# A change to a kernel

A Trainium2 kernel in raw Bass. Each change is traced through the code before it is run; then its result is given, and at the end why.

## The inputs

From the reference program:

~~~python
D_MODEL = 2048
BATCH = 1
SEQ = 256
DEPTH = 1
CHUNK = 64
HG_HEADS = 8
HG_DK = 128
HG_DV = 128
HG_WIDTH = HG_HEADS * HG_DV
AT_HEADS = 16
AT_DH = 64
AT_WIDTH = AT_HEADS * AT_DH
LEFT_CHUNKS = 8
BAND = (LEFT_CHUNKS + 1) * CHUNK
REL_CLIP = 256
N_REL = 2 * REL_CLIP + 1
D_FF = 4 * D_MODEL
N_BRANCH = 2
EPS = 1e-6
D_IN = 4 * HG_WIDTH + 3 * AT_WIDTH + N_BRANCH * D_MODEL
SPLIT_POINTS = (HG_WIDTH, 2 * HG_WIDTH, 3 * HG_WIDTH, 4 * HG_WIDTH,
                4 * HG_WIDTH + AT_WIDTH, 4 * HG_WIDTH + 2 * AT_WIDTH, 4 * HG_WIDTH + 3 * AT_WIDTH)
GRID_W = 64
GM_GROUPS = 8
GM_HEAD = 128
GM_WIDTH = GM_GROUPS * GM_HEAD
CHUNK_2 = 128
NA_HEADS = 16
NA_HEAD_DIM = 64
NA_WIDTH = NA_HEADS * NA_HEAD_DIM
NA_KR = 8
NA_KC = 16
IN_COLS = 2 * GM_WIDTH + 3 * NA_WIDTH + N_BRANCH * D_MODEL
D_FF_2 = 5504
CONV_W = 3
RMS_EPS = 1e-6
LN_EPS = 1e-5
NEG_INF = -1e30
_drawn_inputs = setup_inputs
def setup_inputs(seed=0):
    out = dict(first_inputs(seed))
    for name, value in second_inputs(seed + 1).items():
        if name != "x":
            out[name + "_2"] = value
    return out
def setup_inputs(seed=0):
    import zlib
    import numpy as np
    out = dict(_drawn_inputs(seed))
    spreads = {}
    factors = {'hg_norm_w': 6.794,
     'rel_bias': 5.947,
     'norm_mix_w': 4.459,
     'gm_ln_b_2': 8.0,
     'conv_b_2': 8.0,
     'norm_mlp_w': 8.0}
    for name, (base, spread) in spreads.items():
        noise = np.random.default_rng([zlib.crc32(name.encode()), seed]).standard_normal(out[name].shape)
        drawn = base * np.exp(spread * noise) if base else spread * noise
        out[name] = __import__('jax').numpy.asarray(drawn.astype(out[name].dtype))
    for name, factor in factors.items():
        out[name] = (out[name] * factor).astype(out[name].dtype)
    return out
~~~

## The kernel

This version passes the check below. Parts that the changes do not touch are left out, as marked.

~~~python
from contextlib import ExitStack
import concourse.bass as bass
import numpy as np
from concourse import mybir
F32 = mybir.dt.float32
F32R = mybir.dt.float32r
BF16 = mybir.dt.bfloat16
ALU = mybir.AluOpType
ACT = mybir.ActivationFunctionType
AX_X = mybir.AxisListType.X
ds = bass.ds
P = 128
T = 256
NT = T // P
D = 2048
KD = D // P
HEADS = 8
WIDTH = HEADS * P
# ... lines 19 to 30 left out
SLOTS = 5
LEAD = 4
# ... lines 33 to 38 stand in the diff
class Phase:
    def __init__(self, name, before, iters, blocks, tiles, crosses, shapes=None):
        self.name, self.iters, self.blocks, self.tiles, self.crosses = name, iters, blocks, tiles, crosses
# ... lines 42 to 50 left out
    def block(self, i, b):
        return self.base + self.blocks * i + b
    def tile(self, i, t):
        return self.tbase + self.tiles * i + t
    def cross(self, i, c):
        return self.cbase + self.crosses * i + c
    def slot(self, i, b):
        return self.block(i, b) % SLOTS
# ... lines 59 to 61 left out
        kt, cols = self.shapes.get(b, (KB, P))
# ... lines 63 to 66 left out
    def __init__(self, kind, group, t, value=0, half=0):
        self.kind, self.group, self.t, self.value, self.half = kind, group, t, value, half
# ... lines 69 to 87 left out
FFN = ffn_steps()
# ... lines 89 to 92 left out
def down_units(step):
    nk = FF2 % KB if step.group < 0 else KB
# ... lines 95 to 107 stand in the diff
    out, before = {}, None
    for name, iters, blocks, tiles, crosses, shapes in plan:
        before = out[name] = Phase(name, before, iters, blocks, tiles, crosses, shapes)
    return out
class Link:
    def __init__(self, eng, sem):
        self.eng, self.sem, self.k = eng, sem, 0
    def __call__(self, ins):
        self.k += 1
        ins.then_inc(self.sem, 1)
# ... lines 118 to 121 left out
):
    ph = phases()
    last_phase = ph["ffn2last"]
    with ExitStack() as ctx:
        def sb(name, shape, dt=F32):
            return ctx.enter_context(nc.sbuf_tensor(name, shape, dt))
        def psum(name):
            return ctx.enter_context(nc.psum_tensor(name, [P, 512], F32))
        def sem(name):
            return ctx.enter_context(nc.semaphore(name))
        w_raw = [sb(f"w_raw{s}", [P, BLOCK]) for s in range(SLOTS)]
        w_hi = [sb(f"w_hi{s}", [P, BLOCK], F32R) for s in range(SLOTS)]
        w_lo = [sb(f"w_lo{s}", [P, BLOCK], F32R) for s in range(SLOTS)]
        hT = sb("hT", [P, KD, T])
        XU = sb("XU", [P, KD, 2 * T], F32R)
        XY = sb("XY", [P, KD, 2 * T], F32R)
        G = sb("G", [P, 2 * KD, T])
        Gf = G[:, :, :].rearrange("p a t -> p (a t)")
        U = G[:, 0:KD, :]
        squares = G[:, KD:2 * KD, :]
        masks = sb("masks", [P, 2 * LEVELS + 1, P], BF16)
        ident = sb("ident", [P, P])
        ones = sb("ones", [P, P])
        cols = sb("cols", [P, P])
        convc = sb("convc", [P, 4, 2 * FF2])
        small = sb("small", [P, 64])
        HS = sb("HS", [P, 4, 4, P])
        work = sb("work", [P, 9, T + 2])
        cross = sb("cross", [P, 2, T])
        rs = sb("rs", [P, T])
# ... lines 152 to 162 left out
        acc = [psum("acc0"), psum("acc1")]
        acc_first = psum("acc_first")
        psE, psA, psT, psS, psX = (psum(n) for n in ("psE", "psA", "psT", "psS", "psX"))
        C_MIX1, C_MLP1, C_FIN1, C_MIX2, C_FFN2, C_FIN2, C_LB, C_LNG, C_LNB = 0, 16, 32, 48, 64, 80, 96, 112, 120
# ... lines 167 to 169 left out
        mix_rs, mix_ln = small[:, 24:27], small[:, 28:31]
        tok_r1, tok_ln, tok_ms, tok_rs = (small[:, 40 + 2 * n:42 + 2 * n] for n in range(4))
# ... lines 172 to 174 left out
        def head_value(kind, i):
            if i == HEADS - 1:
                return (v_nat, av_nat)[kind][:, :, :]
            return G[:, KD + 2 * i + kind, :].rearrange("p (a n) -> p a n", a=NT)
        def near_value(i):
# ... lines 180 to 187 stand in the diff
            return work[:, n, 0:T]
        KQ = HS[:, 0, :, :].rearrange("p a t -> p (a t)")
# ... lines 190 to 194 left out
        def score_columns(a, x):
            near = P if x == 1 else T
# ... lines 197 to 201 left out
        four_banks = [acc[0], acc[1], psT, psX]
# ... lines 203 to 212 left out
        def token_part(a, c):
            return Gf[:, a * D + c * CHUNK:a * D + (c + 1) * CHUNK]
        def on_last_chunk(name, step):
# ... lines 216 to 226 stand in the diff
            return (i * 2 + group) * KB + (0 if name.startswith("ffn1") else FF2 % KB)
        def ring_half(group, n):
            return group % 2 * KB + n
        landed = [sem(f"landed{s}") for s in range(SLOTS)]
        hi_done, lo_ready, w_used = sem("hi_done"), sem("lo_ready"), sem("w_used")
        acc_free, cross_ready = sem("acc_free"), sem("cross_ready")
# ... lines 233 to 241 left out
        def S(name):
            if name not in names:
                names[name] = sem(name)
            return names[name]
        TILE_CREDIT = 2
        block = ctx.enter_context(nc.Block())
        @block.sync
        def _(sp):
# ... lines 250 to 258 left out
            def load_x(q):
                sp.dma_start(hT[:, 2 * q:2 * q + 2, :], x_t[:, 2 * q:2 * q + 2, :]).then_inc(x_in[q], 16)
            def side(name, i, b):
                if name == "heads1" and b == 4:
                    offset = i * (2 * N_REL) + 1
                    sp.wait_ge(S("scores_read1"), i * 2)
                    sp.dma_start(bias[:, :, :], bass.AP(tensor=rel_bias.tensor, offset=offset,
                                                        ap=[[1, P], [N_REL, 2], [1, NREL_COLS]])).then_inc(S("bias1_in"), 16)
                if name == "ffn1last" and b == 0:
                    sp.dma_start(HS[:, 0:2, :, :].rearrange("p a b c -> p (a b c)"), w_s_t).then_inc(S("ws_in"), 16)
# ... lines 269 to 279 stand in the diff
                    sp.wait_ge(S("scores_read2"), i * 2)
# ... lines 281 to 303 left out
        def _(pe):
            def products(p, i, b, bank, X, k0, first, last, nk=KB, col=0, width=P, operand=None, ks=None, used=1):
                s = p.slot(i, b)
                hi = w_hi[s][:, 0:nk * width].rearrange("p (k n) -> p k n", k=nk)
                lo = w_lo[s][:, 0:nk * width].rearrange("p (k n) -> p k n", k=nk)
                ks = range(nk) if ks is None else ks
                if col == 0 and ks[0] == 0:
                    pe.wait_ge(lo_ready, p.block(i, b) - RAW + 1)
                def high(k):
                    return nc.tensor.matmul(bank[:, :], hi[:, k, col:col + P], X[:, k0 + k, :],
                                            start=first and k == 0, stop=last and k == nk - 1 and k % 2 == 1,
                                            skip_group_check=True)
                def low(k):
                    return nc.tensor.matmul(bank[:, 0:T], lo[:, k, col:col + P], X[:, k0 + k, 0:T],
                                            start=False, stop=last and k == nk - 1 and k % 2 == 0, skip_group_check=True)
                for k in ks:
                    if operand is not None:
                        pe.wait_ge(*operand(k0 + k))
                    if k % 2 == 0:
                        high(k)
                        done = low(k)
                    else:
                        low(k)
                        done = high(k)
                if col + P == width and used:
                    done.then_inc(w_used, used)
            def value_products(p, b, X, banks, ready, turn=False):
# ... lines 331 to 335 left out
                for k in range(2):
                    pe.wait_ge(*ready(k0 + k))
                    if turn:
                        pe.wait_ge(S("x_turned"), (k0 + k) // 4 + 1)
                    for a in range(NT):
                        bank, first, last = banks[a], k0 + k == 0, k0 + k == KD - 1
                        x_hi, x_lo = (X[:, k0 + k, T * n + a * P:T * n + (a + 1) * P] for n in range(2))
                        if a and turn:
                            x_hi, x_lo = XY[:, k0 + k, 0:P], XY[:, k0 + k, P:T]
                        nc.tensor.matmul(bank[:, :], x_hi, hi[:, k, :], start=first, stop=False, skip_group_check=True)
# ... lines 346 to 351 stand in the diff
                    pe.wait_ge(u_ready, 2 * b + k + 1)
                    for a in range(NT):
                        done = nc.tensor.matmul(banks[a][:, :], U[:, 2 * b + k, a * P:(a + 1) * P],
                                                w_raw[b][:, k * CHUNK:(k + 1) * CHUNK],
                                                start=b + k == 0, stop=False, skip_group_check=True)
                done.then_inc(w_used, 1)
            def token_sums(n, col):
                for a in range(NT):
                    done = nc.tensor.matmul(psT[:, col + a:col + a + 1], sqacc[:, n, a * P:(a + 1) * P], ones[:, 0:1],
                                            start=True, stop=True)
                return done
            def one_by_one(s, base):
                return lambda k: (s, base + k + 1)
            def bank_free(p, i, t):
                pe.wait_ge(acc_free, p.tile(i, t) - 1 + TILE_CREDIT)
# ... lines 367 to 370 left out
            for b in range(p.blocks):
# ... lines 372 to 378 left out
                if b == 9:
                    pe.wait_ge(S("sq_first"), 2)
                    token_sums(0, 0)
                    nc.tensor.matmul(psT[:, NT:NT + 1], sqacc[:, 1, 0:P], ones[:, 0:1], start=True, stop=True).then_inc(S("tok_sum"), 1)
# ... lines 383 to 396 stand in the diff
                def job(i):
                    pe.wait_ge(S("kq_ready"), (LEVELS + 1) * i + n + 1)
# ... lines 399 to 401 left out
                    done = nc.tensor.matmul(bank[:, 0:P], HS[:, 3, 0, :], hs_view(P, [[2 * z, nb], [P + z, 2], [1, z]]), start=True, stop=True)
                    if n == 0:
                        for a in range(NT):
                            done = nc.tensor.matmul(bank[:, (a + 1) * P:(a + 2) * P], HS[:, 0, 3 * a, :], HS[:, 2, a, :],
# ... lines 406 to 460 left out
            after1 = {
# ... lines 462 to 470 left out
                16: [scan_out, prob_transposes(1)],
# ... lines 472 to 506 stand in the diff
                two = p.name.startswith("ffn2")
                back = 1 if p.name.endswith("first") and t < (2 if two else 4) else 2 if two else 3
                pe.wait_ge(acc_free, p.tile(i, t) - back + TILE_CREDIT)
            def ffn(name, i, X, A, ready, operand=None, sums=0):
                p, tile, waited = ph[name], 0, set()
# ... lines 512 to 574 left out
            def mix(i):
# ... lines 576 to 584 left out
                done.then_inc(S("mix_full"), 1)
            after2 = {
# ... lines 587 to 589 left out
                13: [attend(2)],
# ... lines 591 to 597 stand in the diff
            for i in range(ph["ffn2"].iters):
                ffn("ffn2", i, XU, XY, S("act2_ready"))
            ffn("ffn2last", 0, XU, XY, S("act2_ready"))
            last = [(b, s) for b, s in enumerate(FFN["ffn2last"]) if on_last_chunk("ffn2last", s)]
            for b, s in last:
                done = token_downs(last_phase, 0, b, s, XY, (0,), 0)
            done.then_inc(S("first_half"), 1)
# ... lines 605 to 607 left out
        def _(act):
# ... lines 609 to 612 left out
            def round_block(p, i, b):
                c = b + LEAD
                if p is last_phase and c >= p.blocks:
                    return
                s, n = p.slot(i, c), (p.size(c) if c < p.blocks else BLOCK)
                act.wait_ge(landed[s], p.landed(i, c))
                if p.block(i, c) >= RAW + SLOTS:
                    act.wait_ge(w_used, p.block(i, c) - SLOTS + 1)
                act.activation(w_hi[s][:, 0:n], w_raw[s][:, 0:n], ACT.Copy).then_inc(hi_done, 1)
            def copy_cross(p, i, c, b, bank):
                act.wait_ge(w_used, p.block(i, b) + 1)
                act.activation(cross[:, p.cross(i, c) % 2, :], bank[:, T:2 * T], ACT.Copy).then_inc(cross_ready, 1)
# ... lines 625 to 649 left out
            for b in range(p.blocks):
# ... lines 651 to 674 left out
                if b == 19:
                    act.wait_ge(S("masks_in"), 16)
                    act.activation(masks[:, :, :].rearrange("p a b -> p (a b)"), Gf[:, 0:(2 * LEVELS + 1) * P], ACT.Copy).then_inc(S("masks_set"), 1)
                if b in (15, 23, 31):
                    act.wait_ge(w_used, p.block(0, b) + 1)
                    for a in range(NT):
                        value_tile(b // 8, a)
            def round_next(p, i, b):
                if b + 1 < p.blocks:
                    round_block(p, i, b + 1)
                elif i + 1 < p.iters:
# ... lines 686 to 691 stand in the diff
            def softmax_exp(a, nk, x, i):
                act.wait_ge(S(f"max_ready{x}"), i * 2 + a + 1)
                for h in range(2):
                    ins = act.activation(probs[:, a, h, 0:nk], probs[:, a, h, 0:nk], ACT.Exp,
                                         bias=soft[:, 1, a, h:h + 1], accum_out=soft[:, 2, a, h:h + 1])
                    ins.then_inc(S(f"exp_done{x}"), 1)
            def evac_pT(h, x, i):
                n = 3 if x == 1 else 4
                act.wait_ge(S(f"pT_full{x}"), i * 2 + h + 1)
                if h == 0:
                    act.activation(pT[:, 0:n, :], psT[:, 0:n * P], ACT.Copy).then_inc(S(f"pT_ready{x}"), 1)
                else:
                    act.activation(wk(6), psX[:, 0:T], ACT.Copy).then_inc(S(f"pT_ready{x}"), 1)
                    act.activation(wk(7)[:, 0:(n - 2) * P], psX[:, T:n * P], ACT.Copy).then_inc(S(f"pT_ready{x}"), 1)
            def high_of_attention(x, i, X):
                act.wait_ge(S(f"attended{x}"), i + 1)
                act.activation(X[:, ds(i + HEADS, 1), 0:T], psS[:, 0:T].rearrange("p (a t) -> p a t", a=1),
                               ACT.Copy).then_inc(S(f"ybh_ready{x}"), 1)
            for i in range(p.iters):
                for b in range(p.blocks):
# ... lines 712 to 719 stand in the diff
                    if b and b % 2 == 0 and b not in (14, 16):
# ... lines 721 to 742 left out
                    if b == 17:
# ... lines 744 to 746 left out
                        act.activation(wk(5), wk(5), ACT.Exp, scale=-0.5).then_inc(S("o_rstd"), 1)
                        act.wait_ge(S("ya_z1"), i + 1)
# ... lines 749 to 784 stand in the diff
                operand_tile(KD + j, XY, j, fm2[:, j:j + 1], p, 0, j)
                if j:
                    act.wait_ge(sq2_added, j)
                act.activation(sqb[:, 1, :], hT[:, j, :], ACT.Square,
                               scale=cols[:, C_FIN1 + j:C_FIN1 + j + 1]).then_inc(sq2_ready, 1)
# ... lines 790 to 833 left out
            for b in range(p.blocks):
# ... lines 835 to 844 left out
                if b in (23, 31):
                    act.wait_ge(w_used, p.block(0, b) + 1)
                    for a in range(NT):
# ... lines 848 to 850 left out
                        ins.then_inc(S("av_out"), 1)
                if b in (7, 15):
                    act.wait_ge(S("tok_mean"), 2)
                    act.wait_ge(w_used, p.block(0, b) + 1)
                    for a in range(NT):
                        act.activation(values(a)[:, c * CHUNK:(c + 1) * CHUNK], val_banks[c][a][:, :], ACT.Gelu_apprx_tanh,
                                       scale=tok_rs[:, a:a + 1], accum_out=val_sum[:, 2 * c + a:2 * c + a + 1]).then_inc(S("gv_ready"), 1)
            p = ph["heads2"]
            round_block(p, 0, 0)
# ... lines 860 to 868 stand in the diff
                    if b == 6:
                        act.wait_ge(S("ya_z2"), i + 1)
                        act.activation(XU[:, ds(i, 1), 0:T], work[:, 1:2, 0:T], ACT.Copy).then_inc(S("yah_ready2"), 1)
# ... lines 872 to 877 left out
                        evac_pT(1, 2, i)
# ... lines 879 to 885 stand in the diff
                g = chunk_number("ffn2last", 0, FF2 // KB - 1, c)
# ... lines 887 to 940 left out
        def _(pool):
            def add_square(n):
                pool.wait_ge(sq_ready, n + 1)
                nc.gpsimd.tensor_tensor(sqacc[:, 0, :], sqacc[:, 0, :], sqb[:, 0, :], ALU.add).then_inc(sq_added, 1)
                pool.wait_ge(sq_added, n + 1)
# ... lines 946 to 951 left out
            def out_projection(name, n0):
# ... lines 953 to 960 stand in the diff
            pool.wait_ge(stat_done, 2)
            clear_sums()
            p = ph["ffn1last"]
            for b in range(p.blocks):
                add_square(KD + b)
                pool.wait_ge(sq2_ready, b + 1)
                nc.gpsimd.tensor_tensor(sqacc[:, 1, :], sqacc[:, 1, :], sqb[:, 1, :], ALU.add).then_inc(sq2_added, 1)
# ... lines 968 to 972 left out
        def _(dve):
            link = Link(dve, dve_step)
            V = nc.vector
            def mark(ins, s, value):
                ins.then_inc(s, 1)
                dve.wait_ge(s, value)
            def low_part(p, i, b):
                c = b + LEAD
                if p is last_phase and c >= p.blocks:
                    return
                s, n = p.slot(i, c), (p.size(c) if c < p.blocks else BLOCK)
                dve.wait_ge(hi_done, p.block(i, c) - RAW + 1)
                V.tensor_tensor(w_lo[s][:, 0:n], w_raw[s][:, 0:n], w_hi[s][:, 0:n].bitcast(F32),
                                ALU.subtract).then_inc(lo_ready, 1)
            def tile_sum(p, i, c, b, t, bank, dst):
                dve.wait_ge(cross_ready, p.cross(i, c) + 1)
                mark(V.tensor_tensor(dst, bank[:, 0:T], cross[:, p.cross(i, c) % 2, :], ALU.add), acc_free,
                     p.tile(i, t) + 1 + TILE_CREDIT)
# ... lines 991 to 1097 left out
            for i in range(p.iters):
                for b in range(p.blocks):
# ... lines 1100 to 1104 left out
                    if 0 <= n < LEVELS - 1:
                        next_spans(n)
# ... lines 1107 to 1113 stand in the diff
                        scaled_tile(p, i, 0, b, 0, bank, wk(0), S("hf_z"), i + 1)
                    if b == 2:
# ... lines 1116 to 1134 left out
                    if b == 14:
                        softmax_back(0, P, 1, i)
                        softmax_back(1, T, 1, i)
                        low_part(p, i, b)
# ... lines 1139 to 1153 stand in the diff
                    if b == 17:
                        low_of_attention(1, i, XY)
                        dve.wait_ge(S("o_rstd"), i + 1)
                        link(V.tensor_tensor(wk(0), wk(0), wk(5), ALU.mult))
                        mark(V.tensor_tensor(wk(0), wk(0), wk(3), ALU.mult), S("ya_z1"), i + 1)
# ... lines 1159 to 1183 stand in the diff
                link(V.tensor_tensor(h, bank[:, 0:T].rearrange("p (a t) -> p a t", a=1), h, ALU.add))
                mark(V.tensor_tensor(h, bank[:, T:2 * T].rearrange("p (a t) -> p a t", a=1), h, ALU.add), acc_free,
                     p.tile(i, t) + 1 + TILE_CREDIT)
            def low_operand(n, X, j, wcol):
# ... lines 1188 to 1205 stand in the diff
                for b, s in enumerate(FFN[name]):
                    low_part(p, i, b)
                    bank = ffn_bank(p, i, tile)
                    if s.kind == "up" and s.half:
                        tile_sum(p, i, c, b, tile, bank, wk(0))
                        link(V.tensor_tensor(wk(0), wk(0), rs[:, :], ALU.mult))
                        n, at = made(name, i, s.group) + s.t, ring_half(s.group, s.t)
# ... lines 1213 to 1267 left out
            p = ph["heads2"]
            for i in range(p.iters):
# ... lines 1270 to 1276 stand in the diff
                        scaled_tile(p, i, 1, b, 1, bank, wk(7), S("k_z2"), i + 1)
                    if b == 5:
                        scaled_tile(p, i, 2, b, 2, bank, wk(6), S("qk_ready2"), i + 1)
                    if b == 6:
# ... lines 1281 to 1290 left out
                        for h in range(2):
                            part = bias[:, h, :].rearrange("p (j k) -> p j k", k=64)
                            link(V.tensor_tensor(part, part, kTop[:, 0:64].rearrange("p (a k) -> p a k", a=1).to_broadcast([P, 6, 64]), ALU.add))
# ... lines 1294 to 1315 stand in the diff
                    link(V.memset(work[:, val, edge:edge + 1], 0.0))
            dve.wait_ge(rs_ready, 4)
# ... lines 1318 to 1374 left out
            for a in range(NT):
# ... lines 1376 to 1384 left out
                for part in (Gf[:, a * D:a * D + OUT_ACT], final_last[:, a * CHUNK:(a + 1) * CHUNK]):
                    V.tensor_scalar(part, part, small[:, 6 + a:7 + a], None, ALU.mult).then_inc(S("out_scaled0"), 1)
# ... lines 1387 to 1414 stand in the diff
        if step.kind == "up":
            return part(a["w_up"][0], step.half * BLOCK, KB, first + step.t * P)
        return part(a["w_down"][0], first, KB, step.t * P)
    first = 0 if step.group < 0 else (FF2 % KB) * P + (i * 2 + step.group) * BLOCK
# ... lines 1419 to 1465 left out
~~~

## The check

Each version is built for the chip and then run in the instruction-level simulator with its race detector on. The run must end, and the outputs must be finite and agree with the reference within bounds. A version can fail by a data race, a semaphore race, a deadlock, NaN or inf, wrong values, a read of memory that it has not written, or a refusal by the build. The simulator fills memory that was never written with NaN and refuses most reads of bytes that still belong to an earlier tile. The race detector takes semaphore waits and drains, with what follows from them, as order. Queue order serves between TensorE's matmuls and transposes, except in the row-tile case below; on another engine it does not order a compute instruction's write after an earlier compute instruction's read, whatever the distance. It also counts as data races, when nothing orders them, two engines on one PSUM bank and 32-partition quadrant, reads included; two matmuls from different row tiles of one tiling mode into one bank and quadrant; and two Pool instructions in which different Q7 cores both read or both write the same 16 partitions, the cores being counted from each operand's start partition. A wait on an engine's compute instruction covers its earlier compute instructions. Most reads of SBUF or PSUM bytes last written under another tensor's name are refused, padding included.

## Change 1, to the kernel above

~~~diff
--- before.py
+++ after.py
@@ -33,6 +33,9 @@
 RAW = 4
 KB = 8
 CHUNK = 512
+CHUNKS = D // CHUNK
+NEAR_TILES = {"heads1": 5, "heads2": 3}
+HEAD_CHUNK = 2 * P
 OUT_ACT = 3 * D // 8
 LAST_CHUNK = D // CHUNK - 1
 BLOCK = KB * P
@@ -95,13 +98,17 @@
     return [(u // nk, u % nk, nk) for u in (2 * step.t, 2 * step.t + 1)]
 def chunk_number(name, i, group, c):
     return (0 if group < 0 else i * 2 + group + 1) * (D // CHUNK) + c
+def out_order(i, b):
+    if i == 0 and b < 4:
+        return b % 2, b // 2
+    return b // 2, b % 2
 def phases():
-    plan = [("vals1", 1, 32, 0, 0, None), ("heads1", HEADS, 18, 9, 9, None), ("branch1", 2, 16, 16, 16, None), ("out1", 2, 16, 8, 0, None),
+    plan = [("vals1", 1, 32, 0, 0, None), ("heads1", HEADS, 18, 5, 5, None), ("branch1", CHUNKS, 2 * KB // 2, 0, 0, None), ("out1", 2, 16, 8, 0, None),
             ("ffn1first", 1, *ffn_counts("ffn1first"), None),
             ("ffn1", FF1 // KB // 2 - 1, *ffn_counts("ffn1"), None),
             ("ffn1last", 1, *ffn_counts("ffn1last"), None),
-            ("gmv", 1, 32, 0, 0, None), ("heads2", HEADS, 14, 7, 7, None),
-            ("branch2", 2, 16, 16, 16, None), ("out2", 2, 16, 8, 0, None),
+            ("gmv", 1, 32, 0, 0, None), ("heads2", HEADS, 14, 3, 3, None),
+            ("branch2", CHUNKS, 2 * KB // 2, 0, 0, None), ("out2", 2, 16, 8, 0, None),
             ("ffn2first", 1, *ffn_counts("ffn2first"), None),
             ("ffn2", FF2 // KB // 2, *ffn_counts("ffn2"), None),
             ("ffn2last", 1, *ffn_counts("ffn2last"), None)]
@@ -180,8 +187,8 @@
             if i < 5:
                 return G[:, (8, 9, 12, 16, 20)[i], :].rearrange("p (a n) -> p a n", a=NT)
             return (AT[:, 0:NT, :], v_nat[:, :, :], av_nat[:, :, :])[i - 5]
-        def head2_bank(i, t):
-            return acc[(7 * i + t) % 2]
+        def head_bank(t):
+            return acc[(t + 1) % 2]
         def values(a):
             return Gf[:, 24 * T + a * WIDTH:24 * T + (a + 1) * WIDTH]
         def wk(n):
@@ -216,11 +223,15 @@
             return name == "ffn2last" and down_units(step)[0][0] == LAST_CHUNK
         def complete(step):
             return step.kind == "up" and step.half == 1
-        def gate_of(i, b):
-            j, half = divmod(b, 2)
-            return i * 16 + (4 * (j // 2) + 2 * half + j % 2)
-        def mixed_before(b, blocks):
-            return [b // 2 - 1] if b and b % 2 == 0 else [b // 2] if b == blocks - 1 else []
+        gate_banks = [acc_first, acc[0]]
+        branch_banks = [[psT, psX], [acc[1], psA]]
+        turn_banks = [[acc[0], acc_first], [psE, psS]]
+        def head_gates(i, a):
+            return Gf[:, 4 * T * i + a * CHUNK:4 * T * i + (a + 1) * CHUNK]
+        def chunk_gates(c, a, kind):
+            return G[:, 8 * c + 2 * a + kind:8 * c + 2 * a + kind + 5:4, :]
+        def turn_tiles(c, n):
+            return turn_banks[c % 2][n][:, :].rearrange("p (a t) -> p a t", a=2)
         def made(name, i, group):
             if group < 0:
                 return 0
@@ -269,11 +280,11 @@
                     sp.dma_start(HS[:, 2:4, :, :].rearrange("p a b c -> p (a b c)"),
                                  bass.AP(tensor=mix_bias.tensor, offset=0, ap=[[0, P], [1, WIDTH]])).then_inc(S("bs_in"), 16)
                     sp.dma_start(kTop[:, 0:64], window).then_inc(S("bs_in"), 16)
-                    sp.wait_ge(S("mz_ready1"), KD)
+                    sp.wait_ge(S("m_ready1"), 2 * CHUNKS)
                     sp.dma_start(Gf[:, 0:2 * WIDTH],
                                  bass.AP(tensor=norm_rows.tensor, offset=0, ap=[[0, P], [1, 2 * WIDTH]])).then_inc(S("bs_in"), 16)
                 if name == "ffn2first" and b == 0:
-                    sp.wait_ge(S("mz_ready2"), KD)
+                    sp.wait_ge(S("m_ready2"), 2 * CHUNKS)
                     sp.dma_start(final_row, bass.AP(tensor=norm_rows.tensor, offset=2 * WIDTH, ap=[[0, P], [1, D]])).then_inc(S("bs_in"), 16)
                 if name == "heads2" and b == 4:
                     offset = i * (2 * RPB_R * RPB_C) + RPB_BACK
@@ -346,6 +357,19 @@
                         nc.tensor.matmul(bank[:, :], x_hi, lo[:, k, :], start=False, stop=False, skip_group_check=True)
                         done = nc.tensor.matmul(bank[:, :], x_lo, hi[:, k, :], start=False, stop=last, skip_group_check=True)
                 done.then_inc(w_used, 1)
+            def token_block(p, i, b, X, k0, banks, first, last):
+                s = p.slot(i, b)
+                hi = w_hi[s][:, :].rearrange("p (k n) -> p k n", k=2)
+                lo = w_lo[s][:, :].rearrange("p (k n) -> p k n", k=2)
+                pe.wait_ge(lo_ready, p.block(i, b) - RAW + 1)
+                for k in range(2):
+                    for a in range(NT):
+                        bank = banks[a]
+                        x_hi, x_lo = (X[:, k0 + k, T * n + a * P:T * n + (a + 1) * P] for n in range(2))
+                        nc.tensor.matmul(bank[:, :], x_hi, hi[:, k, :], start=first and k == 0, stop=False, skip_group_check=True)
+                        nc.tensor.matmul(bank[:, :], x_hi, lo[:, k, :], start=False, stop=False, skip_group_check=True)
+                        done = nc.tensor.matmul(bank[:, :], x_lo, hi[:, k, :], start=False, stop=last and k == 1, skip_group_check=True)
+                done.then_inc(w_used, 1)
             def raw_products(b, banks):
                 pe.wait_ge(landed[b], 16)
                 for k in range(2):
@@ -383,14 +407,26 @@
                     rms_sum()
                     pe.wait_ge(c_in, 16)
             p = ph["heads1"]
-            def in_tiles(p, i, X, after, bank_of):
+            def in_tiles(p, i, X, after):
+                near = NEAR_TILES[p.name]
                 for b in range(p.blocks):
                     t = b // 2
-                    if b % 2 == 0:
-                        bank_free(p, i, t)
+                    if t < near and b % 2 == 0:
+                        if t == 0:
+                            pe.wait_ge(acc_free, p.tile(i, 0) + TILE_CREDIT)
+                        else:
+                            bank_free(p, i, t)
+                        if t == 1:
+                            pe.wait_ge(S(f"gates_ready{p.name[-1]}"), NT * i)
                     if i == 0 and b in (0, 2):
                         pe.wait_ge(S("vals_out" if p.name == "heads1" else "av_out"), NT * (1 + 2 * (p.name == "heads1") + b // 2))
-                    products(p, i, b, bank_of(t), X, KB * (b % 2), b % 2 == 0, b % 2 == 1)
+                    if t < near:
+                        products(p, i, b, head_bank(t), X, KB * (b % 2), b % 2 == 0, b % 2 == 1)
+                    else:
+                        if t == near and b % 2 == 0:
+                            pe.wait_ge(acc_free, p.tile(i, near - 2) + 1 + TILE_CREDIT)
+                        k0 = 2 * (b - 2 * near)
+                        token_block(p, i, b, X, k0, gate_banks, k0 == 0, k0 == KD - 2)
                     for job in after.get(b, []):
                         job(i)
             def level_products(n):
@@ -472,35 +508,56 @@
                 17: [attend(1), scan_rms],
             }
             for i in range(p.iters):
-                in_tiles(p, i, XU, after1, lambda t: acc_first if t == 0 else acc[(t - 1) % 2])
+                in_tiles(p, i, XU, after1)
+            def turn_chunk(x, c):
+                pe.wait_ge(S(f"mixed{x}"), NT * (c + 1))
+                if c >= 2:
+                    pe.wait_ge(S(f"m_ready{x}"), 2 * (c - 1))
+                for n in range(2):
+                    bank = turn_banks[c % 2][n]
+                    for j in range(2):
+                        for a in range(NT):
+                            done = nc.tensor.transpose(bank[:, (2 * j + a) * P:(2 * j + a + 1) * P],
+                                                       G[:, 8 * c + 4 * n + 2 * a, j * P:(j + 1) * P], ident[:, :])
+                    done.then_inc(S(f"m_turned{x}"), 1)
             def branches(name):
+                p, x = ph[name], name[-1]
+                X = XY if name == "branch1" else XU
+                heads = ph["heads" + x]
+                pe.wait_ge(S(f"ya_ready{x}"), HEADS - 1)
+                for c in range(p.iters):
+                    for b in range(p.blocks):
+                        kind, k0 = b // 4, 2 * b
+                        if b % 4 == 0 and c:
+                            pe.wait_ge(S(f"branch_read{x}"), NT * (2 * c - 1 + kind))
+                        if c == 0 and b == 3:
+                            pe.wait_ge(S(f"ya_ready{x}"), HEADS)
+                        if c == 0 and b == 4:
+                            pe.wait_ge(S(f"yb_ready{x}"), HEADS)
+                            pe.wait_ge(acc_free, heads.tile(HEADS, 0) + TILE_CREDIT)
+                        token_block(p, c, b, X, k0, branch_banks[kind], b % 4 == 0, b % 4 == 3)
+                        if b == 2 and c:
+                            if c == 1:
+                                pe.wait_ge(S(f"gates_ready{x}"), NT * HEADS)
+                            turn_chunk(x, c - 1)
+            def out_projection(name):
                 p = ph[name]
-                X = XY if name == "branch1" else XU
-                x = name[-1]
+                X, x = XU if name == "out1" else XY, name[-1]
+                def mixed(k):
+                    return S(f"m_ready{x}"), k // 2 + 1
                 for i in range(p.iters):
                     for b in range(p.blocks):
-                        pe.wait_ge(acc_free, p.tile(i, b) - 3 + TILE_CREDIT)
-                        if b < 2:
-                            pe.wait_ge(acc_free, p.tbase - 1 + b + TILE_CREDIT)
+                        t, half = out_order(i, b)
+                        if half == 0:
+                            bank_free(p, i, t)
                         if i + b == 0:
-                            pe.wait_ge(S(f"ya_ready{x}"), HEADS - 1)
-                            products(p, i, b, four_banks[0], X, 0, True, True, ks=range(KB - 1), used=0)
-                        elif i == 0 and b == 1:
-                            pe.wait_ge(S(f"yb_ready{x}"), HEADS)
-                            products(p, i, b, four_banks[1], X, KB, True, True, used=0)
-                            pe.wait_ge(S(f"ya_ready{x}"), HEADS)
-                            products(p, i, 0, four_banks[0], X, 0, True, True, ks=(KB - 1,), used=2)
-                        else:
-                            products(p, i, b, four_banks[b % 4], X, KB * (b % 2), True, True)
-            def out_projection(name):
-                p = ph[name]
-                X = XU if name == "out1" else XY
-                for i in range(p.iters):
-                    for b in range(p.blocks):
-                        if b % 2 == 0:
-                            bank_free(p, i, b // 2)
-                        products(p, i, b, acc[b // 2 % 2], X, KB * (b % 2), b % 2 == 0, b % 2 == 1,
-                                 operand=one_by_one(S(f"m_ready{name[-1]}"), 0) if b < 2 else None)
+                            pe.wait_ge(S(f"m_ready{x}"), 2 * (CHUNKS - 1))
+                        if i == 0 and b == 1:
+                            pe.wait_ge(S(f"branch_read{x}"), NT * 2 * CHUNKS)
+                        products(p, i, b, acc[t % 2], X, KB * half, half == 0, half == 1,
+                                 operand=mixed if i == 0 and b in (0, 2) else None)
+                        if i == 0 and b == 1:
+                            turn_chunk(x, CHUNKS - 1)
             branches("branch1")
             out_projection("out1")
             def ffn_bank_free(p, i, t):
@@ -591,7 +648,7 @@
             }
             p = ph["heads2"]
             for i in range(p.iters):
-                in_tiles(p, i, XY, after2, lambda t: head2_bank(i, t))
+                in_tiles(p, i, XY, after2)
             branches("branch2")
             out_projection("out2")
             ffn("ffn2first", 0, XU, XY, S("act2_ready"), operand=one_by_one(x_ready, 2 * KD), sums=3 * KD)
@@ -686,6 +743,12 @@
                     round_block(p, i + 1, 0)
             p = ph["heads1"]
             round_block(p, 0, 0)
+            def sigmoid_gates(x, i):
+                p, scales = ph[f"heads{x}"], mix_rs if x == 1 else tok_rs
+                act.wait_ge(w_used, p.block(i, p.blocks - 1) + 1)
+                for a in range(NT):
+                    act.activation(head_gates(i, a), gate_banks[a][:, :], ACT.Sigmoid, scale=scales[:, a:a + 1])\
+                       .then_inc(S(f"gates_ready{x}"), 1)
             def sigmoid_of(n, wait_name, done_name, i):
                 act.wait_ge(S(wait_name), i + 1)
                 act.activation(wk(4), wk(n), ACT.Sigmoid).then_inc(S(done_name), 1)
@@ -712,8 +775,11 @@
                     t = b // 2
                     if b == 0:
                         round_next(p, i, b)
+                        if i:
+                            sigmoid_gates(1, i - 1)
                     if b % 2:
-                        copy_cross(p, i, t, b, acc_first if t == 0 else acc[(t - 1) % 2])
+                        if t < NEAR_TILES["heads1"]:
+                            copy_cross(p, i, t, b, head_bank(t))
                         round_next(p, i, b)
                     if b == 1:
                         sigmoid_of(0, "hf_z", "hf_sig", i)
@@ -749,36 +815,38 @@
                         act.activation(XY[:, ds(i, 1), 0:T], work[:, 0:1, 0:T], ACT.Copy).then_inc(S("yah_ready1"), 1)
             def free_cross(p, i, t):
                 act.wait_ge(acc_free, p.tile(i, t) - 1 + TILE_CREDIT)
+            def mixed_high(x, c, X):
+                for n in range(2):
+                    j = 4 * c + 2 * n
+                    act.wait_ge(S(f"m_turned{x}"), 2 * c + n + 1)
+                    act.activation(X[:, j:j + 2, 0:T], turn_tiles(c, n), ACT.Copy).then_inc(S(f"mh_ready{x}"), 1)
             def branches(name, X):
-                p, x = ph[name], name[-1]
-                act.wait_ge(S(f"gates_z{x}"), HEADS)
-                for i in range(p.iters):
+                p, x = ph[name], int(name[-1])
+                sigmoid_gates(x, HEADS - 1)
+                for c in range(p.iters):
                     for b in range(p.blocks):
-                        round_block(p, i, b)
-                        gate = G[:, ds(gate_of(i, b), 1), :]
-                        act.activation(gate, gate, ACT.Sigmoid).then_inc(S(f"gates_ready{x}"), 1)
-                        free_cross(p, i, b)
-                        copy_cross(p, i, b, b, four_banks[b % 4])
-                        for j in mixed_before(b, p.blocks):
-                            act.wait_ge(S(f"mz_ready{x}"), i * 8 + j + 1)
-                            act.activation(X[:, ds(i * 8 + j, 1), 0:T], work[:, 2 * (j % 2):2 * (j % 2) + 1, 0:T], ACT.Copy)\
-                               .then_inc(S(f"mh_ready{x}"), 1)
+                        round_block(p, c, b)
+                        if b == 3 and c:
+                            mixed_high(x, c - 1, X)
             def operand_tile(n, X, j, wcol, p, i, t):
                 act.wait_ge(acc_free, p.tile(i, t) + 1 + TILE_CREDIT)
                 act.wait_ge(sq_added, n)
                 act.activation(sqb[:, 0:1, :], hT[:, ds(j, 1), :], ACT.Square).then_inc(sq_ready, 1)
                 act.activation(X[:, ds(j, 1), 0:T], hT[:, ds(j, 1), :], ACT.Copy, scale=wcol).then_inc(uh_ready, 1)
-            def out_projection(name, X, n0, c0):
+            def out_projection(name, M, X, n0, c0):
                 p = ph[name]
                 for i in range(p.iters):
                     for b in range(p.blocks):
                         round_block(p, i, b)
-                        if b % 2:
-                            j = i * 8 + b // 2
-                            operand_tile(n0 * KD + j, X, j, cols[:, ds(j + c0, 1)], p, i, b // 2)
+                        t, half = out_order(i, b)
+                        if i == 0 and b == 1:
+                            mixed_high(name[-1], CHUNKS - 1, M)
+                        if half:
+                            j = i * 8 + t
+                            operand_tile(n0 * KD + j, X, j, cols[:, ds(j + c0, 1)], p, i, t)
             branches("branch1", XU)
             act.preload_act_table_set("natural_log_exp_and_others")
-            out_projection("out1", XY, 0, C_MLP1)
+            out_projection("out1", XU, XY, 0, C_MLP1)
             act.wait_ge(stat_done, 2)
             rstd(rs[:, :], psS[:, 0:T], D, eps_rms, rs1[:, :], rs_ready)
             def next_operand(p, j):
@@ -860,9 +928,11 @@
             for i in range(p.iters):
                 for b in range(p.blocks):
                     t = b // 2
-                    if b % 2:
-                        copy_cross(p, i, t, b, head2_bank(i, t))
+                    if b % 2 and t < NEAR_TILES["heads2"]:
+                        copy_cross(p, i, t, b, head_bank(t))
                     round_next(p, i, b)
+                    if b == 0 and i:
+                        sigmoid_gates(2, i - 1)
                     if b == 1:
                         act.wait_ge(S("u_z"), i + 1)
                         act.activation(wk(0), wk(0), ACT.Gelu_apprx_tanh).then_inc(S("u_ready"), 1)
@@ -879,7 +949,7 @@
                     if b == 13:
                         high_of_attention(2, i, XU)
             branches("branch2", XY)
-            out_projection("out2", XU, 2, C_FFN2)
+            out_projection("out2", XY, XU, 2, C_FFN2)
             act.wait_ge(stat_done, 5)
             rstd(rs[:, :], psS[:, 0:T], D, eps_rms, rs1[:, :], rs_ready)
             def final_squares(c, halves):
@@ -953,8 +1023,9 @@
                 p = ph[name]
                 for i in range(p.iters):
                     for b in range(p.blocks):
-                        if b % 2:
-                            add_square(i * 8 + (n0 * KD + b // 2))
+                        t, half = out_order(i, b)
+                        if half:
+                            add_square(i * 8 + (n0 * KD + t))
             pool.wait_ge(stat_done, 1)
             clear_sums()
             out_projection("out1", 0)
@@ -1107,7 +1178,7 @@
                     if 0 <= n + 1 < LEVELS:
                         widen_spans(n + 1, i)
                     t = b // 2
-                    bank = acc_first if t == 0 else acc[(t - 1) % 2]
+                    bank = head_bank(t)
                     if b == 1:
                         if i == 0:
                             dve.wait_ge(rs_ready, 1)
@@ -1139,15 +1210,6 @@
                     if b == 12:
                         softmax_front(0, P, 1, i)
                         softmax_front(1, T, 1, i)
-                    if b in (11, 13, 15, 17):
-                        n = (b - 11) // 2
-                        tile_sum(p, i, 5 + n, b, 5 + n, bank, wk(8))
-                        ins = V.tensor_tensor(G[:, ds(i * 4 + n, 1), :], work[:, 8:9, 0:T],
-                                              rs[:, :].rearrange("p (a t) -> p a t", a=1), ALU.mult)
-                        if n == 3:
-                            mark(ins, S("gates_z1"), i + 1)
-                        else:
-                            link(ins)
                     if b == 16:
                         dve.wait_ge(S("o_copied"), i + 1)
                         mark(V.tensor_tensor(wk(4), wk(0), wk(0), ALU.mult), S("o_sq"), i + 1)
@@ -1159,25 +1221,33 @@
                         dve.wait_ge(S("yah_ready1"), i + 1)
                         mark(V.tensor_tensor(XY[:, ds(i, 1), T:2 * T], work[:, 0:1, 0:T],
                                              XY[:, ds(i, 1), 0:T].bitcast(F32), ALU.subtract), S("ya_ready1"), i + 1)
+            def mixed_low(x, c, X):
+                for n in range(2):
+                    j = 4 * c + 2 * n
+                    dve.wait_ge(S(f"mh_ready{x}"), 2 * c + n + 1)
+                    mark(V.tensor_tensor(X[:, j:j + 2, T:2 * T], turn_tiles(c, n), X[:, j:j + 2, 0:T].bitcast(F32), ALU.subtract),
+                         S(f"m_ready{x}"), 2 * c + n + 1)
+            def gated(x, p, c, kind):
+                dve.wait_ge(w_used, p.block(c, 4 * kind + 3) + 1)
+                dve.wait_ge(S(f"gates_ready{x}"), 2 * NT * (c + 1))
+                for a in range(NT):
+                    gate = chunk_gates(c, a, kind)
+                    mark(V.tensor_tensor(gate, branch_banks[kind][a][:, :].rearrange("p (h n) -> p h n", h=2), gate, ALU.mult),
+                         S(f"branch_read{x}"), NT * (2 * c + kind) + a + 1)
             def branches(name, X):
                 p, x = ph[name], name[-1]
-                for i in range(p.iters):
+                for c in range(p.iters):
                     for b in range(p.blocks):
-                        low_part(p, i, b)
-                        j, half = divmod(b, 2)
-                        at = 2 * (j % 2)
-                        z = work[:, at + half:at + half + 1, 0:T]
-                        tile_sum(p, i, b, b, b, four_banks[b % 4], wk(at + half))
-                        gate = G[:, ds(gate_of(i, b), 1), :]
-                        dve.wait_ge(S(f"gates_ready{x}"), i * 16 + b + 1)
-                        link(V.tensor_tensor(z, z, gate, ALU.mult))
-                        if half:
-                            mark(V.tensor_tensor(wk(at), wk(at), wk(at + 1), ALU.add), S(f"mz_ready{x}"), i * 8 + j + 1)
-                        for j in mixed_before(b, p.blocks):
-                            dve.wait_ge(S(f"mh_ready{x}"), i * 8 + j + 1)
-                            mark(V.tensor_tensor(X[:, ds(i * 8 + j, 1), T:2 * T], work[:, 2 * (j % 2):2 * (j % 2) + 1, 0:T],
-                                                 X[:, ds(i * 8 + j, 1), 0:T].bitcast(F32), ALU.subtract),
-                                 S(f"m_ready{x}"), i * 8 + j + 1)
+                        low_part(p, c, b)
+                        if b == 3:
+                            gated(x, p, c, 0)
+                            if c:
+                                mixed_low(x, c - 1, X)
+                        if b == 7:
+                            gated(x, p, c, 1)
+                            for a in range(NT):
+                                m = chunk_gates(c, a, 0)
+                                mark(V.tensor_tensor(m, m, chunk_gates(c, a, 1), ALU.add), S(f"mixed{x}"), NT * c + a + 1)
             def add_to_residual(p, i, b, t, bank, j):
                 dve.wait_ge(w_used, p.block(i, b) + 1)
                 h = hT[:, ds(j, 1), :]
@@ -1188,18 +1258,21 @@
                 dve.wait_ge(uh_ready, n + 1)
                 mark(V.scalar_tensor_tensor(X[:, ds(j, 1), T:2 * T], hT[:, ds(j, 1), :], wcol,
                                             X[:, ds(j, 1), 0:T].bitcast(F32), ALU.mult, ALU.subtract), x_ready, n + 1)
-            def out_projection(name, X, n0, c0):
+            def out_projection(name, M, X, n0, c0):
                 p = ph[name]
                 for i in range(p.iters):
                     for b in range(p.blocks):
                         low_part(p, i, b)
-                        if b % 2:
-                            j = i * 8 + b // 2
-                            add_to_residual(p, i, b, b // 2, acc[b // 2 % 2], j)
+                        t, half = out_order(i, b)
+                        if i == 0 and b == 1:
+                            mixed_low(name[-1], CHUNKS - 1, M)
+                        if half:
+                            j = i * 8 + t
+                            add_to_residual(p, i, b, t, acc[t % 2], j)
                             low_operand(n0 * KD + j, X, j, cols[:, ds(j + c0, 1)])
+            branches("branch1", XU)
             link(V.tensor_tensor(fm2, cols[:, C_FIN1:C_FIN1 + KD], cols[:, C_MIX2:C_MIX2 + KD], ALU.mult))
-            branches("branch1", XU)
-            out_projection("out1", XY, 0, C_MLP1)
+            out_projection("out1", XU, XY, 0, C_MLP1)
             dve.wait_ge(rs_ready, 2)
             def ffn1(name, i):
                 p, tile, c = ph[name], 0, 0
@@ -1270,7 +1343,7 @@
                 for b in range(p.blocks):
                     low_part(p, i, b)
                     t = b // 2
-                    bank = head2_bank(i, t)
+                    bank = head_bank(t)
                     if b == 1:
                         scaled_tile(p, i, 0, b, 0, bank, wk(0), S("u_z"), i + 1)
                     if b == 3:
@@ -1294,22 +1367,13 @@
                     if b == 7:
                         softmax_front(0, T, 2, i)
                         softmax_front(1, T, 2, i)
-                    if b in (7, 9, 11, 13):
-                        n = (b - 7) // 2
-                        tile_sum(p, i, 3 + n, b, 3 + n, bank, wk(8))
-                        ins = V.tensor_tensor(G[:, ds(i * 4 + n, 1), :], work[:, 8:9, 0:T],
-                                              rs[:, :].rearrange("p (a t) -> p a t", a=1), ALU.mult)
-                        if n == 3:
-                            mark(ins, S("gates_z2"), i + 1)
-                        else:
-                            link(ins)
                     if b == 9:
                         softmax_back(0, T, 2, i)
                         softmax_back(1, T, 2, i)
                     if b == 13:
                         low_of_attention(2, i, XU)
             branches("branch2", XY)
-            out_projection("out2", XU, 2, C_FFN2)
+            out_projection("out2", XY, XU, 2, C_FFN2)
             dve.wait_ge(S("conv_in"), 16)
             for val in range(2):
                 for edge in (0, T + 1):
@@ -1387,28 +1451,33 @@
 def weight_block(a, name, i, b):
     def part(w, row, ntiles, col, ncols=P):
         return w[row:row + ntiles * P, col:col + ncols].reshape(ntiles, P, ncols).transpose(1, 0, 2)
+    def gates(w, row, col):
+        return np.concatenate([part(w, row, 2, col + n * D, HEAD_CHUNK) for n in range(2)], axis=2)
     half = b % 2
     if name == "heads1":
         t = b // 2
         starts = [1, 0, 3, 5, 4]
-        col = starts[t] * WIDTH + i * P if t < 5 else (7 * WIDTH + (t - 5) // 2 * D + (t - 5) % 2 * P + i * (2 * P))
-        return part(a["w_in"][0], half * BLOCK, KB, col)
+        if t >= len(starts):
+            return gates(a["w_in"][0], (b - 2 * len(starts)) * (2 * P), 7 * WIDTH + i * HEAD_CHUNK)
+        return part(a["w_in"][0], half * BLOCK, KB, starts[t] * WIDTH + i * P)
     if name == "vals1":
         c = b // (KD // 2)
         return part(a["w_in"][0], b % (KD // 2) * (2 * P), 2, (6, 2)[c % 2] * WIDTH + c // 2 * CHUNK, CHUNK)
     if name == "heads2":
         t = b // 2
         starts = [0, 3, 2]
-        col = starts[t] * WIDTH + i * P if t < 3 else (5 * WIDTH + (t - 3) // 2 * D + (t - 3) % 2 * P + i * (2 * P))
-        return part(a["w_in_2"][0], half * BLOCK, KB, col)
+        if t >= len(starts):
+            return gates(a["w_in_2"][0], (b - 2 * len(starts)) * (2 * P), 5 * WIDTH + i * HEAD_CHUNK)
+        return part(a["w_in_2"][0], half * BLOCK, KB, starts[t] * WIDTH + i * P)
     if name == "gmv":
         return part(a["w_in_2"][0], b % (KD // 2) * (2 * P), 2, (1, 4)[b // KD] * WIDTH + b % KD // (KD // 2) * CHUNK, CHUNK)
     if name == "branch1":
-        return part((a["w_branch_a"], a["w_branch_b"])[half][0], 0, KB, i * (8 * P) + b // 2 * P)
+        return part((a["w_branch_a"], a["w_branch_b"])[b // 4][0], b % 4 * (2 * P), 2, i * CHUNK, CHUNK)
     if name == "branch2":
-        return part(a["w_branch_2"][0], half * BLOCK, KB, i * (8 * P) + b // 2 * P)
+        return part(a["w_branch_2"][0], b * (2 * P), 2, i * CHUNK, CHUNK)
     if name in ("out1", "out2"):
-        return part((a["w_out"] if name == "out1" else a["w_out_2"])[0], half * BLOCK, KB, i * (8 * P) + b // 2 * P)
+        t, half = out_order(i, b)
+        return part((a["w_out"] if name == "out1" else a["w_out_2"])[0], half * BLOCK, KB, i * (8 * P) + t * P)
     step = FFN[name][b]
     if name.startswith("ffn1"):
         first = (i * 2 + step.group) * BLOCK
~~~

### Trace

1. The hunks in order.
 - Constants: `CHUNKS`=4, `NEAR_TILES`, `HEAD_CHUNK`=256.
 - `out_order`, and the plan: heads1 has 5 tiles and crosses, heads2 has 3, and a branch phase has 4 trips of 8 blocks with no tiles.
 - `head_bank(t)` replaces `head2_bank` and the `acc_first` rule. New bank lists and G views appear.
 - SP: the waits move from `mz_ready` to `m_ready` >= 8.
 - PE: `token_block`, `in_tiles`, `turn_chunk`, `branches` and `out_projection` change.
 - ACT: `sigmoid_gates` and `mixed_high` are new, and `free_cross` leaves the branches.
 - Pool: out order.
 - DVE: gate tiles removed from the heads, `mixed_low` and `gated` added, and the `fm2` product moved after `branches`.
 - Host: weight packing.

2. Block counts. heads1 keeps 18 blocks and heads2 keeps 14. A branch phase goes from 2*16 to 4*8 = 32. Every `token_block` increments `w_used` once, so block numbers, slots and `lo_ready` stay aligned. The two old skipped or doubled increments (`used=0`, `used=2`) go together.

3. Gate weights. heads1 block b=10+q packs rows 256q and two 256-column parts, giving [P,2,512] = 1024 columns, one BLOCK. PE uses k0 = 2*(b-10) = 0,2,...,14; start falls at k0=0 and stop at 14. The columns 7*WIDTH + n*D + 256i fit `D_IN`. heads2 gives b-6 = 0..7 and 5*WIDTH, which fit `IN_COLS`.

4. Head banks. heads1 t=0..4 use acc1, acc0, acc1, acc0, acc1. t=0 waits `tile(i,0)+2`, which is reached when the previous head's last tile (acc1) is summed. t=1 waits for tile t-2 and for `gates_ready` >= 2i, so acc0 and acc_first of head i-1 have been read. b=10 waits `tile(i,3)+3`, so acc0 is drained before the gates. heads2: t=0..2 are acc1, acc0, acc1, and b=6 waits for tile 1 on acc0. Each reuse has a reader's increment behind it.

5. Could ACT and PE block each other over the gates? At (i,0) ACT waits for `w_used` of head i-1's last block. That block was rounded four blocks ahead, and DVE reaches its low part without the gates. PE needs the gates only at t=1. No cycle.

6. The cross buffer has two halves. Tile n's PE start waits until tile n-2 is summed, and ACT reads after PE's `w_used`. Tile and cross counts fall equally, 5/5 and 3/3, so the old parity logic holds.

7. First use of acc1 after the value phases. At i=0, b=0 the wait is `vals_out` >= 6, or `av_out` >= 2; the last value chunk is awaited only at b=2. Previously t=0 used acc_first (heads1) or acc0 (heads2); now it is acc1. Does the last value chunk live in acc1? The bank lists for those chunks are left out. The old heads2 code shows only that acc0 was free after chunk 2. If acc0 and acc1 are one pair, the b=0 wait covers both; if acc1 belongs to chunk 3, PE would write it while ACT reads. The printed lines do not decide this.

8. G layout. `head_gates(i,a)` fills Gf from 1024i+512a, which is tiles 4i+2a and 4i+2a+1, one per kind. `chunk_gates(c,a,kind)` takes tiles 8c+2a+kind and +4, heads 2c and 2c+1. The last case is 27:32:4 = 27, 31, inside 32. The old gates filled the same four tiles per head and earlier, so head values (G 16+2i, or 8, 9, 12, 16, 20) are not hit sooner. Head 4's gates hit tiles 16..19, the values of heads 0 and 1, long consumed; the `w_used` wait orders that.

9. Branch operands. Kind 0 is b=0..3 with k 0..7; b=3 waits `ya_ready` >= 8 for k=7. b=4 waits `yb_ready` >= 8 and the last head tile, freeing acc1. Rows b%4*256 (branch1) and b*256 (branch2) match. Is psT/psX free at b=0 with only `ya_ready` >= 7? `evac_pT` reads them before the attention matmuls it feeds, which precede on PE. Which bank `scan_rms` uses is left out. psA is first written at b=4, after both waits for 8.

10. Branch counts. c=1, b=0 waits `branch_read` >= 2, and kind 0 of c=0 ends at 2. b=4 waits 4, where kind 1 ends at 4. c=3 waits 10 and 12, matching. `gated` waits `gates_ready` >= 4(c+1); at c=3 that is 16 = NT*HEADS, which `sigmoid_gates(x, 7)` supplies first thing.

11. Turning. In c=1 after b=2, PE waits for gates 16 (frees acc0, acc_first) and `mixed` >= 2, set at c=0, b=7. Chunk 1 uses psE and psS, whose head readers precede ya/yb_ready 8. Chunk 2 waits `m_ready` >= 2, chunk 3 waits 4. Transposes put head 2c+n, column half j, token tile a at (2j+a)*128; `turn_tiles` reads j-major, and X tiles 4c+2n+j match. ACT copies bank n first and DVE waits `mh_ready` before reading the same bank, so they do not collide on it. Output is fp32 from fp32, legal in PSUM.

12. The operand buffers. mixed writes XU in layer one, and PE's head reads of XU are complete once `m_turned` arrives, since the Trainium skill's TensorE page says matmuls complete in program order. Layer two swaps XU and XY symmetrically.

13. Out projection. The order at i=0 is (0,0), (1,0), (0,1), (1,1), the same in all engines and in packing. b=0 waits `m_ready` >= 6, so acc0's turn of chunk 2 is read. b=1 waits `branch_read` >= 16, so acc1 is drained. Then chunk 3 turns in psE/psS. b=2 asks `m_ready` k//2+1: 5..8. ACT and DVE serve chunk 3 at b=1, before any tile sum, and blocks 0..3 are rounded already. No deadlock.

14. `fm2` moved after `branches`: DVE then has seen `gates_ready` 16, so ACT's last `mix_rs` read is over even if the columns overlap. SP's loads into G wait `m_ready` = 8, after the last transpose, so G is no longer needed.

15. Weighing. Counts, layouts and bank handovers close in the printed lines. The riskiest new access is head tile 0 writing acc1 on the old b=0 wait; `vals_out`/`av_out` closes it if acc1 is not in the last chunk, which stays unseen. Next is psT/psX at branch b=0. No printed line shows a fault, so the forecast is a pass, with a data race as the main alternative.

Verdict before the run: it passes the check (chance of passing: 66 in 100).

### Result

The version passed the check. It also gave the right result on a Trainium2 chip.

## Why change 1 passed

A near version deadlocked:

~~~text
DeadlockException: Deadlock detected!
simulate(): machine quiescent with 10 timeline(s) still parked — deadlock:
  Core 0: SP is stuck at I-1037 (DMACopy, kernel.py:284): mz_ready1 (Sem137) is 0 and must be >= 16. Nothing found on this core adds to it.
  Core 0: ACT is stuck at I-20656 (EventSemaphore, just before kernel.py:678): landed1 (Sem101) is 1536 and must be >= 1552. SP I-1039 (DMACopy, kernel.py:268) would add 16, but comes 1 instruction after I-1037, where SP is stuck; 96 more instructions would add to it.
[cut]
~~~

From that version to this one:

~~~diff
--- before.py
+++ after.py
@@ -281,9 +281,9 @@
                                  bass.AP(tensor=mix_bias.tensor, offset=0, ap=[[0, P], [1, WIDTH]])).then_inc(S("bs_in"), 16)
                     sp.dma_start(kTop[:, 0:64], window).then_inc(S("bs_in"), 16)
-                    sp.wait_ge(S("mz_ready1"), KD)
+                    sp.wait_ge(S("m_ready1"), 2 * CHUNKS)
                     sp.dma_start(Gf[:, 0:2 * WIDTH],
                                  bass.AP(tensor=norm_rows.tensor, offset=0, ap=[[0, P], [1, 2 * WIDTH]])).then_inc(S("bs_in"), 16)
                 if name == "ffn2first" and b == 0:
-                    sp.wait_ge(S("mz_ready2"), KD)
+                    sp.wait_ge(S("m_ready2"), 2 * CHUNKS)
                     sp.dma_start(final_row, bass.AP(tensor=norm_rows.tensor, offset=2 * WIDTH, ap=[[0, P], [1, D]])).then_inc(S("bs_in"), 16)
                 if name == "heads2" and b == 4:
~~~

The change deletes the only DVE code that increments `mz_ready1` and `mz_ready2`: `mark(V.tensor_tensor(wk(at), wk(at), wk(at + 1), ALU.add), S(f"mz_ready{x}"), ...)`. SP waited on those names before loading norm rows over G and into `final_row`. In this version SP waits `S("m_ready1"), 2 * CHUNKS`, which is 8. `mixed_low` marks `m_ready` with `2 * c + n + 1`, so chunk 3 brings 7 and 8. By then the transposes, the last readers of the mixed gates in G, are done: `mh_ready` follows `m_turned`, and `m_ready` follows `mh_ready`. So the wait can be met, and the load of `Gf[:, 0:2 * WIDTH]` is ordered after G's last use.

The near version kept `sp.wait_ge(S("mz_ready1"), KD)`. Its message says `mz_ready1` is 0, must be >= 16, and "Nothing found on this core adds to it". SP stops at I-1037. The weight load I-1039 stands behind it on SP, so `landed1` stays at 1536 and ACT starves at 1552. The two SP waits are the only lines that differ. The rule, that a wait needs enough increments, comes from the code and the message. The second wait, on `mz_ready2`, was not reached in that run.

The trace in hindsight. The forecast was right. Step 14 reached the deciding wait: `m_ready` = 8 comes after the last transpose; steps 11 and 13 support its counts. It did not say that the increments of `mz_ready` vanish, the fault of the near version. Step 8's "The old gates filled the same four tiles per head and earlier" holds: the old code wrote tiles 4i to 4i+3 in the same head's b=11 to 17 (heads1) or 7 to 13 (heads2); the new sigmoid writes the same tiles only after the head's last block. The result settles for the simulator the doubts of steps 7 and 9 about acc1 and psT/psX; both rested on left-out lines.

To carry over. When a rewrite removes the only increments of a semaphore, look for every wait on that name, on the DMA-issuing engine too, and check that the replacement reaches its count after the last use of the buffer about to be overwritten.
